# A change to a kernel

A Trainium2 kernel in raw Bass. Each change is traced through the code before it is run; then its result is given, and at the end why.

## The inputs

From the reference program:

~~~python
D_MODEL = 1024
BATCH = 1
SEQ = 256
DEPTH = 2
D_FF = 2816
EPS = 1e-6
FOURIER_GROUPS = 8
FOURIER_GROUP_DIM = 128
FOURIER_WIDTH = FOURIER_GROUPS * FOURIER_GROUP_DIM
DIL_PAIRS = ((128, 1), (512, 4), (2048, 16))
DIL_HEADS_PER_GROUP = 2
DIL_HEAD_DIM = 64
DIL_HEADS = DIL_HEADS_PER_GROUP * len(DIL_PAIRS)
DIL_WIDTH = DIL_HEADS * DIL_HEAD_DIM
DIL_OUT_WIDTH = DIL_HEADS_PER_GROUP * DIL_HEAD_DIM
DIFF_HEADS = 4
DIFF_HEAD_DIM = 64
DIFF_QK_WIDTH = DIFF_HEADS * 2 * DIFF_HEAD_DIM
DIFF_V_DIM = 2 * DIFF_HEAD_DIM
DIFF_V_WIDTH = DIFF_HEADS * DIFF_V_DIM
SUBLN_EPS = 1e-5
Q_BLOCK = 128
IN_WIDTH = FOURIER_WIDTH + 3 * DIL_WIDTH + 2 * DIFF_QK_WIDTH + DIFF_V_WIDTH
N_BRANCHES = 3
NUM_BUCKETS = 32
MAX_DISTANCE = 1024
N_BIAS_HEADS = DIL_HEADS + DIFF_HEADS
NEG_INF = -1e30
DEPTH_2 = 1
MOBA_HEADS = 8
MOBA_HEAD_DIM = 128
MOBA_WIDTH = MOBA_HEADS * MOBA_HEAD_DIM
MOBA_BLOCK = 256
MOBA_TOPK = 3
MOBA_QCHUNK = 32
ROPE_DIM = MOBA_HEAD_DIM // 4
ROPE_THETA = 500000.0
def setup_inputs(seed=0):
    out = dict(first_inputs(seed))
    for name, value in second_inputs(seed + 1).items():
        if name != "x":
            out[name + "_2"] = value
    return out
def setup_inputs(seed=0):
    import zlib
    import numpy as np
    out = dict(_drawn_inputs(seed))
    spreads = {}
    factors = {}
    for name, (base, spread) in spreads.items():
        noise = np.random.default_rng([zlib.crc32(name.encode()), seed]).standard_normal(out[name].shape)
        drawn = base * np.exp(spread * noise) if base else spread * noise
        out[name] = jnp.asarray(drawn.astype(out[name].dtype))
    for name, factor in factors.items():
        out[name] = (out[name] * factor).astype(out[name].dtype)
    return out
~~~

## The kernel

This version passes the check below. Parts that the changes do not touch are left out, as marked.

~~~python
import math
from contextlib import ExitStack
import concourse.bass as bass
from concourse import mybir
import numpy as np
F32 = mybir.dt.float32
U32 = mybir.dt.uint32
I32 = mybir.dt.int32
F32R = mybir.dt.float32r
ALU = mybir.AluOpType
ACT = mybir.ActivationFunctionType
AX = mybir.AxisListType
P = 128
TOK = 256
TT = TOK // P
D = 1024
DC = D // P
LAYERS = 2
D_FF = 2816
FF_TILES = D_FF // P
UNIT = DC * P
TILE_UNITS = 3
TILE = TILE_UNITS * UNIT
RING = 4
BUFS = 4
EPS1, EPS2, SUBLN_EPS = 1e-6, 1e-5, 1e-5
# ... lines 27 to 42 left out
OUTS = DC // 2
# ... lines 44 to 50 left out
MOE_RING = DC
EXPERT_TILES = EXPERTS * DC + 4
EXTRA = 4
# ... lines 54 to 60 stand in the diff
ADA_COLS = 3
STARTS = (0, 75, 152)
MQK0, LOW0, GQK0, GR0, GV0, SG0, SOUT0 = 8, 24, 25, 33, 41, 49, 81
# ... lines 64 to 75 left out
LAYER_LAST = [{t: max(k for k in range(LU) if layer_place(l, k)[0] == t) for t in {layer_place(l, k)[0] for k in range(LU)}} for l in range(LAYERS)]
SECOND_LAST = {t: max(k for k in range(SU) if second_place(k)[0] == t) for t in {second_place(k)[0] for k in range(SU)}}
GLA_UNITS = ((34, 35, 36), (37, 38), (39, 40), (41, 42), (43, 44), (45, 46), (47, 48), ())
LP_FFN1, LP_MIX, LP_FFN2, LP_BGATE, LP_SUBLN, LP_LAMI, LP_LAM = 0, 8, 16, 24, 48, 49, 51
LP = 56
(C_X, C_GFIN, C_BADA, C_N1, C_GLAB, C_GLAN, C_BMERGE, C_N2, C_NF) = (0, 8, 16, 64, 72, 76, 78, 94, 102)
COLS = 112
K_ID, K_ONES, K_EPS, KONST = 0, 128, 384, 392
# ... lines 84 to 91 left out
AT_BIAS, AT_RING, AT_UNITS, AT_HS, AT_REST = 4384, 9504, 21792, 29984, 34080
SBUF_BASE, SBUF_FLOATS = 16512, 53208
def build(nc, stream, experts, x_in, konst_in, cpad_in, layer_in, lam_in, cols_in, relb_in, onehot_in, konst1_in,
          konst2_in, bias_rows, out):
    with ExitStack() as ctx:
# ... lines 97 to 101 left out
        def sem(name):
            return ctx.enter_context(nc.semaphore(name))
        x = sb("x", AT_X, [P, DC, TOK])
        small = sb("small", AT_SMALL, [P, 64])
        mod = sb("mod", AT_MOD, [P, ADA])
        modgain = sb("modgain", AT_MODGAIN, [P, 2 * DC])
        cols = sb("cols", AT_COLS, [P, COLS])
        konst = sb("konst", AT_KONST, [P, KONST])
        both_gain = sb("both_gain", AT_LP, [P, DC])
        both_weight = sb("both_weight", AT_LP + DC, [P, DC])
        cpad = sb("cpad", AT_CPAD, [P, DC, 32])
        lp_all = sb("lp_all", AT_LPALL, [P, LAYERS, LP])
# ... lines 114 to 116 left out
        ring = sb("ring", AT_RING, [P, RING, TILE])
        u_hi = [sb(f"u_hi{i}", AT_UNITS + 2 * i * UNIT, [P, UNIT], F32R) for i in range(BUFS)]
# ... lines 119 to 121 left out
        sq = rest("sq", 0, DC, TOK)
# ... lines 123 to 140 left out
        S = [rest(f"S{i}", 11520 + 768 * i, 768) for i in range(3)]
# ... lines 142 to 214 left out
        slots += [sb("slot4", AT_UNITS + 3 * TILE, [P, TILE])]
        slots += [sb(f"slot{5 + j}", AT_UNITS + j * TILE, [P, TILE]) for j in range(3)]
# ... lines 217 to 220 left out
        std_tok = small[:, 32:34]
        rtok2 = small[:, 34:36]
        ysum = small[:, 40:42]
        ystd = small[:, 44:46]
        yrec = small[:, 46:48]
        rtok = small[:, 16:18]
        osum = small[:, 48:56]
        ps = ctx.enter_context(nc.psum_tensor("ps", [P, 8, 512], F32))
        ident = konst[:, K_ID:K_ID + P]
        ones = konst[:, K_ONES:K_ONES + P]
        ones_tok = konst[:, K_ONES:K_ONES + TOK]
        eps_col = {EPS1: konst[:, K_EPS:K_EPS + 1], EPS2: konst[:, K_EPS + 1:K_EPS + 2]}
        one_col = konst[:, K_EPS + 2:K_EPS + 3]
# ... lines 234 to 237 left out
        before = konst2[:, K2_BEFORE:K2_BEFORE + P]
# ... lines 239 to 253 left out
        SSUM, DOWN = 2, 4
        FIRST_VALUES, SECOND_VALUES = (4, 5, 6, 7), (2, 3, 5, 7)
        VEC_BANKS = (2, 3, 4, 5)
        FSUM = 7
# ... lines 258 to 260 left out
        tile_landed = [sem(f"tile_landed{i}") for i in range(RING)]
        unit_started, unit_hi, unit_lo = sem("unit_started"), sem("unit_hi"), sem("unit_lo")
# ... lines 263 to 266 left out
        rel_landed, konst1_landed, konst2_landed = sem("rel_landed"), sem("konst1_landed"), sem("konst2_landed")
        cpad_ready = sem("cpad_ready")
        lam_landed, cpad_landed = sem("lam_landed"), sem("cpad_landed")
        xt_ready = sem("xt_ready")
        vec_ready, vec_taken = sem("vec_ready"), sem("vec_taken")
# ... lines 272 to 278 stand in the diff
        qk_ready = sem("qk_ready")
        qk_taken, gates_scaled = sem("qk_taken"), sem("gates_scaled")
        gate_ready, gate_moved, up_ready, up_moved = sem("gate_ready"), sem("gate_moved"), sem("up_ready"), sem("up_moved")
# ... lines 282 to 331 left out
        def buffer_of(l, k):
            return k % BUFS if l == LAYERS else layer_buffer(k)
        def place_of(l, k):
            t, pos = second_place(k) if l == LAYERS else layer_place(l, k)
# ... lines 336 to 340 left out
        def raw_unit(l, k):
            t, pos = place_of(l, k)
            return ring[:, t % RING, pos * UNIT:(pos + 1) * UNIT]
        IN_PART, OUT_PART = slice(0, 2 * DC * P), slice(2 * DC * P, TILE)
# ... lines 345 to 363 left out
        block = ctx.enter_context(nc.Block())
        @block.sync
        def _(sp):
# ... lines 367 to 375 stand in the diff
            sp.dma_start(lamv[:, :, :], lam_in).then_inc(lam_landed, 16)
            def wait_free(l, t):
                last = SECOND_LAST if l == LAYERS else LAYER_LAST[l]
                if t in last:
                    sp.wait_ge(unit_lo, unit_count(l, last[t]))
                else:
                    sp.wait_ge(ada_used, ADA_PLACES.index((l, t)) + 1)
            for t in range(RING, STARTS[LAYERS] + RING):
                l = 1 if t - RING >= STARTS[1] else 0
                wait_free(l, t - RING - STARTS[l])
                sp.dma_start(ring[:, t % RING, :], stream[t]).then_inc(tile_landed[t % RING], 16)
# ... lines 387 to 390 left out
            for t in range(RING, ST):
                wait_free(LAYERS, t - RING)
                sp.dma_start(ring[:, t % RING, :], stream[STARTS[LAYERS] + t]).then_inc(tile_landed[t % RING], 16)
                if t == ST - 4:
                    sp.wait_ge(gates_ready, LAYERS * DC + 2)
                    extra_rows(1)
                    extra_columns(1)
            def first_expert_tile(j):
                part = IN_PART if j < 4 else slice(0, TILE)
                sp.dma_start(slot(j)[:, part], experts[j][:, part]).then_inc(moe_landed[j], 16)
            wait_free(LAYERS, ST - RING)
            first_expert_tile(0)
            sp.wait_ge(gates_ready, LAYERS * DC + DC)
            first_expert_tile(4)
            sp.wait_ge(ys_ready, LAYERS * DC + DC)
            extra_rows(0)
            extra_columns(0)
            for j in range(1, RING):
                wait_free(LAYERS, ST - RING + j)
                first_expert_tile(j)
            sp.wait_ge(out_ready, LAYERS * OUTS + OUTS)
# ... lines 412 to 419 left out
            def expert_pass(p):
                for j in range(4):
                    sp.wait_ge(hid_ready, p * (EXPERTS * PAIRS) + j // 2 + 1)
# ... lines 423 to 433 left out
                with sp.Fori(2, EXPERTS - 1) as e:
                    rest_of_tiles(e, slice(0, TILE))
# ... lines 436 to 450 left out
            for t in range(TT):
                sp.wait_ge(out_made, t + 1)
                sp.dma_start(out[t * P:(t + 1) * P, :], y_tok[:, t, :]).then_inc(tokens_moved, 16)
# ... lines 454 to 460 stand in the diff
                heads = slice(2 * g, 2 * g + 2) if g < DIL_GROUPS else slice(2 * g, BIAS_HEADS)
                pool.wait_ge(vec_taken, g + 1)
                n = heads.stop - heads.start
# ... lines 464 to 469 left out
            pool.wait_ge(scores_made, LAYERS * UNITS)
            pool.dma_start(konst2[:, :], konst2_in).then_inc(konst2_landed, 16)
            pool.wait_ge(out_ready, LAYERS * OUTS + OUTS)
# ... lines 473 to 479 left out
            diagonals(cols[:, C_NF:C_NF + DC])
        @block.scalar
        def _(a):
            def round_unit(l, k, g=0):
                t, pos = place_of(l, k)
                if pos == 0:
                    a.wait_ge(tile_landed[t % RING], landed_count(t, g))
                behind = 3 if l < LAYERS and FFN2 <= k < FFN2 + 3 else 4
                a.wait_ge(unit_started, l * LU + g * 12 + (k + 6 - behind))
                nc.scalar.activation(u_hi[buffer_of(l, k)][:, :], raw_unit(l, k), ACT.Copy).then_inc(unit_hi, 1)
            def next_unit(l, k):
                if k < LU:
                    round_unit(l, k)
                else:
                    assert place_of(l + 1, k - LU)[1] > 0
                    a.wait_ge(unit_started, l * LU + (k + 2))
                    nc.scalar.activation(u_hi[layer_buffer(k - LU)][:, :], raw_unit(l + 1, k - LU), ACT.Copy).then_inc(unit_hi, 1)
            def squares(q, sq=sq):
                for b in range(OUTS):
                    a.wait_ge(x_ready, q * OUTS + (b + 1))
                    nc.scalar.activation(sq[:, 2 * b:2 * b + 2, :], x[:, 2 * b:2 * b + 2, :], ACT.Square).then_inc(sq_ready, 1)
            def round_x(q, gain):
                for b in range(OUTS):
                    a.wait_ge(x_ready, q * OUTS + (b + 1))
                    for c in (2 * b, 2 * b + 1):
                        op = nc.scalar.activation(hs[:, c, 0, :], x[:, c, :], ACT.Copy, scale=lp_all[:, q // 3, gain + c:gain + c + 1])
                    op.then_inc(h_hi, 1)
                    nc.scalar.activation(sq[:, 2 * b:2 * b + 2, :], x[:, 2 * b:2 * b + 2, :], ACT.Square).then_inc(sq_ready, 1)
            def root(q, eps, bank=SSUM):
                a.wait_ge(ssum_ready, q + 1)
                nc.scalar.activation(std[:, 0:TOK], ps[:, bank, 0:TOK], ACT.Sqrt, bias=eps_col[eps],
                                     scale=1.0 / D).then_inc(std_ready, 1)
            def ffn(l, f):
                k0 = (FFN1, FFN2)[f]
                def move_gate(i, g=0):
                    a.wait_ge(gate_ready, f_count(l, f, i, g))
                    nc.scalar.activation(gu[:, (i - 1) % 4, 0, :], ps[:, 2 * (i % 2), TOK:2 * TOK], ACT.Copy).then_inc(gate_moved, 1)
                def move_up(i, g=0):
                    a.wait_ge(up_ready, f_count(l, f, i, g))
                    nc.scalar.activation(gu[:, (i - 1) % 4, 1, :], ps[:, 2 * (i % 2) + 1, TOK:2 * TOK], ACT.Copy).then_inc(up_moved, 1)
                def silu_of(i, g=0):
                    s = (i - 1) % 4
                    a.wait_ge(gu_scaled, f_count(l, f, i, g))
                    nc.scalar.activation(gu[:, s, 0, :], gu[:, s, 0, :], ACT.Silu).then_inc(silu_ready, 1)
                if l > 0 or f > 0:
                    round_x(l * 3 + 2 * f, (LP_FFN1, LP_FFN2)[f])
                if f == 1:
# ... lines 527 to 542 stand in the diff
                move_up(1)
                round_unit(l, k0 + 7)
                if l == 0 and f == 0:
                    a.wait_ge(cpad_landed, 16)
                    nc.scalar.activation(cpad[:, :, :], cpad[:, :, :], ACT.Silu).then_inc(cpad_ready, 1)
                with a.Fori(0, (FF_TILES - 2) // 4) as g:
                    for s in range(4):
                        kg = k0 + 5 + 3 * s
                        round_unit(l, kg + 3, g)
                        move_gate(2 + s, g)
                        round_unit(l, kg + 4, g)
                        silu_of(2 + s, g)
                        move_up(2 + s, g)
# ... lines 556 to 569 stand in the diff
                nc.scalar.activation(vecs[0:BIAS_HEADS, g, :], ps[0:BIAS_HEADS, VEC_BANKS[g], :], ACT.Copy).then_inc(vec_taken, 1)
# ... lines 571 to 585 stand in the diff
                def take_proj(r):
                    a.wait_ge(proj_ready, l * PROJ + r + 1)
                    half, t = divmod(r % 4, 2)
                    f = rtok[:, t:t + 1]
                    if r < 2:
                        nc.scalar.activation(vc[:, t, :], ps[:, 4 + t, :], ACT.Copy, scale=f).then_inc(proj_taken, 1)
                    elif r < 4:
                        nc.scalar.activation(vb[:, t, :], ps[:, 6 + t, 0:384], ACT.Copy, scale=f)
                        nc.scalar.activation(a_tok[:, t, 0:P], ps[:, 6 + t, 384:512], ACT.Copy, scale=f).then_inc(proj_taken, 1)
                    else:
                        n = 512 - half * P
                        nc.scalar.activation(a_tok[:, t, P + half * 512:P + half * 512 + n], ps[:, SECOND_VALUES[2 * half + t], 0:n],
                                             ACT.Copy, scale=f).then_inc(proj_taken, 1)
                for r in range(QK_CHUNKS):
                    round_unit(l, QK0 + r + 3)
                    if r == 1:
                        root(l * 3 + 1, EPS1)
                def exps(u):
                    a.wait_ge(max_ready, l * UNITS + u + 1)
                    cm, cs, su = C_MAX[u % 3], C_SUM[u % 3], S[u % 3]
                    if u < DIL_UNITS:
                        nc.scalar.activation(su[:, :], su[:, :], ACT.Exp, bias=small[:, cm:cm + 1], accum_out=small[:, cs:cs + 1]).then_inc(exp_ready, 1)
                    else:
                        for m in range(2):
                            half = su[:, m * TOK:(m + 1) * TOK]
                            e = nc.scalar.activation(half, half, ACT.Exp, bias=small[:, cm + m:cm + m + 1], accum_out=small[:, cs + m:cs + m + 1])
                        e.then_inc(exp_ready, 1)
                def take_pt(u):
                    a.wait_ge(pt_ready, l * UNITS + u + 1)
                    n = 768 if u < DIL_UNITS else 256
                    nc.scalar.activation(PT[:, u % 2, 0:n], ps[:, 4:6, :].rearrange("p a b -> p (a b)")[:, 0:n],
                                         ACT.Copy).then_inc(pt_taken, 1)
                for c in range(DC - 1):
                    round_unit(l, V10 + c + 3)
                    if c == 0:
                        a.wait_ge(lamdot_ready, l + 1)
                        nc.scalar.activation(small[:, 2:4], small[:, 0:2], ACT.Exp).then_inc(lamexp_ready, 1)
# ... lines 623 to 632 left out
                for u in range(UNITS + 1):
# ... lines 634 to 637 left out
                    for c in SPLIT_AT.get(u, ()):
                        round_unit(l, V20 + c)
# ... lines 640 to 643 left out
                    if w == DIL_UNITS - 1:
                        a.wait_ge(ob_ready, l + 1)
                        nc.scalar.activation(obs[:, 0, :], ps[:, 6, 0:TOK], ACT.Copy).then_inc(ob_hi, 1)
                    if w >= DIL_UNITS and w % 2 == 1:
                        hh = (w - DIL_UNITS) // 2
                        a.wait_ge(oc_ready, l * DIFF_HEADS + hh + 1)
                        nc.scalar.activation(oc[:, hh, :], ps[:, 6, 0:TOK], ACT.Copy).then_inc(oc_taken, 1)
                a.wait_ge(oc_taken, l * DIFF_HEADS + DIFF_HEADS)
                nc.scalar.activation(sq[:, 0:4, :], oc[:, :, :], ACT.Square).then_inc(osq_ready, 1)
                for r in range(6, PROJ):
                    take_proj(r)
                def take_sines(j):
                    a.wait_ge(dft2_ready, l * (FOURIER_GROUPS // 2) + j + 1)
                    pq = ps[:, 2 + j % 2, :].rearrange("p (a b) -> p a b", b=TOK)
                    nc.scalar.activation(fsin[:, j % 2, :, 0:P - 1], pq[:, :, COSINES:TOK], ACT.Copy).then_inc(sines_taken, 1)
                def round_four(j):
                    a.wait_ge(four_made, l * (FOURIER_GROUPS // 2) + j + 1)
                    nc.scalar.activation(fours[:, 2 * j:2 * j + 2, 0, :], fraw[:, j % 2, :, :], ACT.Copy).then_inc(four_hi, 1)
                for g in range(FOURIER_GROUPS):
                    a.wait_ge(dft1_ready, l * FOURIER_GROUPS + g + 1)
                    nc.scalar.activation(dft1[:, g % 2, :], ps[:, 4 + g % 2, 0:TOK], ACT.Copy).then_inc(dft1_taken, 1)
                    if g == 1:
                        a.wait_ge(ossum_ready, l + 1)
                        nc.scalar.activation(osum, osum, ACT.Sqrt, bias=eps_col[SUBLN_EPS], scale=1.0 / P).then_inc(ostd_ready, 1)
# ... lines 668 to 675 left out
                nc.scalar.activation(ocs[:, :, 0, :], ps[:, 0:2, :].rearrange("p a (b c) -> p (a b) c", c=TOK), ACT.Copy, scale=small[:, 6:7]).then_inc(oc_hi, 1)
                def round_merged(m):
                    a.wait_ge(merged_made, l * DC + m + 1)
                    nc.scalar.activation(ms[:, m, 0, :], mraw[:, m % 2, :], ACT.Copy).then_inc(merged_hi, 1)
# ... lines 680 to 695 left out
            L, Q = LAYERS, LAYERS * 3
            nc.scalar.activation(small[:, 36:37], one_col, ACT.Sqrt)
            for b in range(OUTS):
                a.wait_ge(x_ready, Q * OUTS + (b + 1))
                for c in (2 * b, 2 * b + 1):
                    op = nc.scalar.activation(sq[:, c, :], x[:, c, :], ACT.Square, scale=both_weight[:, c:c + 1])
                op.then_inc(sq_ready, 1)
            a.wait_ge(ssum_ready, Q + 1)
            nc.scalar.activation(std[:, 0:TOK], ps[:, SSUM, 0:TOK], ACT.Sqrt, bias=eps_both, scale=1.0 / D).then_inc(std_ready, 1)
# ... lines 705 to 707 left out
            def take_pair(r, bank, dst, scale=1.0):
                a.wait_ge(proj_ready, L * PROJ + r + 1)
                nc.scalar.activation(dst, ps[:, bank, :].rearrange("p (a b) -> p a b", b=TOK), ACT.Copy, scale=scale).then_inc(proj_taken, 1)
            def take_tok(r, bank, dst):
                a.wait_ge(proj_ready, L * PROJ + r + 1)
                nc.scalar.activation(dst, ps[:, bank, :], ACT.Copy).then_inc(proj_taken, 1)
# ... lines 714 to 717 left out
            for b in range(OUTS):
                nc.scalar.activation(sq_plain[:, 2 * b:2 * b + 2, :], x[:, 2 * b:2 * b + 2, :], ACT.Square).then_inc(sq_ready, 1)
            for c in range(DC - 2, DC):
                round_unit(L, c + 3)
            a.wait_ge(ssum_ready, Q + 2)
            nc.scalar.activation(std[:, TOK:2 * TOK], ps[:, SSUM, 0:TOK], ACT.Sqrt, bias=eps_col[EPS1], scale=1.0 / D).then_inc(std_ready, 1)
# ... lines 724 to 731 left out
            nc.scalar.activation(glow[0:RANK, :], ps[0:RANK, 6, 0:TOK], ACT.Copy).then_inc(proj_taken, 1)
# ... lines 733 to 745 left out
            for u in range(HEADS + 3):
# ... lines 747 to 749 left out
                if 2 <= u < HEADS + 2:
                    a.wait_ge(pt_ready, U0 + u - 1)
                    nc.scalar.activation(mPT[:, u % 2, :], ps[:, 4, 0:384], ACT.Copy).then_inc(pt_taken, 1)
                if u >= 3:
                    a.wait_ge(oa_ready, u - 2)
                    nc.scalar.activation(oas[:, u - 3, 0, :], ps[:, 6 + (u - 3) % 2, 0:TOK], ACT.Copy).then_inc(oa_hi, 1)
# ... lines 756 to 760 left out
                if u == 9:
                    a.wait_ge(sp_ready, 4)
                    nc.scalar.activation(gtmp[:, :], gtmp[:, :], ACT.Ln, bias=one_col).then_inc(sp_ready, 1)
# ... lines 764 to 789 left out
            for i in range(OUTS):
                a.wait_ge(go_ready, i + 1)
                nc.scalar.activation(sq[:, 2 * i:2 * i + 2, :], ps[:, 4 + i, :].rearrange("p (a b) -> p a b", b=TOK), ACT.Square).then_inc(osq_ready, 1)
            def round_merged2(m):
                a.wait_ge(merged_made, L * DC + m + 1)
                nc.scalar.activation(ms2[:, m, 0, :], mraw2[:, m % 2, :], ACT.Copy).then_inc(merged_hi, 1)
# ... lines 796 to 802 left out
            def root_heads(i):
                a.wait_ge(ossum_ready, L + i + 1)
                nc.scalar.activation(std[:, i * 512:(i + 1) * 512], ps[:, i, :], ACT.Sqrt, bias=eps_col[EPS2], scale=1.0 / GLA_DV).then_inc(ostd_ready, 1)
            def round_go(i):
                a.wait_ge(go_made, i + 1)
                nc.scalar.activation(gos[:, 2 * i:2 * i + 2, 0, :], go[:, 2 * i:2 * i + 2, :], ACT.Copy).then_inc(go_hi, 1)
# ... lines 809 to 819 left out
            for m in range(2, DC):
                k0 = SG0 + 4 * m
# ... lines 822 to 832 left out
            nc.scalar.activation(rlog[:, :], ps[:, 0, 0:TOK], ACT.Copy).then_inc(route_taken, 1)
            a.wait_ge(ssum_ready, Q + 3)
            nc.scalar.activation(std_tok, ps[:, 6, 0:TT], ACT.Sqrt, bias=eps_col[EPS2], scale=1.0 / D).then_inc(std_ready, 1)
            def take_htok(i):
                half, t = divmod(i, TT)
                a.wait_ge(htok_ready, i + 1)
                nc.scalar.activation(h_tok[:, t, half * 512:half * 512 + 512], ps[:, 2 + i, :], ACT.Copy, scale=rtok2[:, t:t + 1]).then_inc(htok_taken, 1)
            a.wait_ge(rstd_ready, Q + 3)
# ... lines 841 to 850 left out
            nc.scalar.activation(total[:, :], ps[:, 1, 0:EXPERTS], ACT.Copy).then_inc(route_taken, 1)
            a.wait_ge(route_ready, 3)
            nc.scalar.activation(wtT[:, :], ps[:, 1, 0:TOK], ACT.Copy).then_inc(route_taken, 1)
            a.wait_ge(rows_ready, 2)
            for i, bank in enumerate((0, 7)):
                nc.scalar.activation(gate_rows[:, i * 512:(i + 1) * 512], ps[:, bank, :], ACT.Copy).then_inc(rows_taken, 1)
            for i, bank in enumerate((0, 7)):
                part = slice(i * CAP, (i + 1) * CAP)
                nc.scalar.activation(gate_half[part, :], ps[part, bank, :], ACT.Copy).then_inc(rows_taken, 1)
            a.wait_ge(flags_ready, 1)
            again = a.value_load(flags[0:1, 1:2], min_val=0, max_val=1)
            def take_places(n, b):
                a.wait_ge(placeT_ready, n + 1)
                nc.scalar.activation(placeT[:, b, :], ps[:, 5, 0:TOK], ACT.Copy).then_inc(placeT_taken, 1)
            def take_hidden(n, j):
                a.wait_ge(hid_ready, n * PAIRS + (j + 1))
                nc.scalar.activation(hid_tok[:, j % 2, :], ps[:, j % 2, 0:2 * P], ACT.Copy).then_inc(htok_copied, 1)
            def expert_step(n, j, b, last=False):
                a.wait_ge(glu_ready, n * PAIRS + (j + 1))
# ... lines 870 to 896 left out
            for i in range(2):
                nc.scalar.activation(norm_rows[:, i * 512:(i + 1) * 512], ps[:, (2, 5)[i], :], ACT.Copy).then_inc(rows_taken, 1)
# ... lines 899 to 905 left out
            nc.scalar.activation(squared[:, :], y_tok[:, 0, :], ACT.Square, accum_out=ysum[:, 0:1]).then_inc(ssum_ready, 1)
            a.wait_ge(ssum_ready, Q + 5)
            nc.scalar.activation(ystd, ysum, ACT.Sqrt, bias=eps_col[EPS2], scale=1.0 / D).then_inc(std_ready, 1)
        @block.vector
        def _(v):
            step = Steps(v, dve_step)
            L, Q = LAYERS, LAYERS * 3
            known = ADA_ROUNDS[2] * ADA_COLS
            def low_unit(l, k, g=0):
                v.wait_ge(unit_hi, unit_count(l, k, g))
                after = l < LAYERS and k >= LU
                raw = raw_unit(l + 1, k - LU) if after else raw_unit(l, k)
                b = layer_buffer(k - LU) if after else buffer_of(l, k)
                nc.vector.tensor_tensor(u_lo[b][:, :], raw, u_hi[b][:, :].bitcast(F32), ALU.subtract).then_inc(unit_lo, 1)
# ... lines 920 to 923 left out
            def sum_squares(q):
                v.wait_ge(sq_ready, q * OUTS + OUTS)
                for n in (4, 2):
                    step(nc.vector.tensor_tensor(sq[:, 0:n, :], sq[:, 0:n, :], sq[:, n:2 * n, :], ALU.add))
                nc.vector.tensor_tensor(sqsum[:, :], sq[:, 0, :], sq[:, 1, :], ALU.add).then_inc(sqsum_ready, 1)
# ... lines 929 to 933 left out
            def low_x(q, gain, b):
                v.wait_ge(h_hi, q * OUTS + (b + 1))
                for c in (2 * b, 2 * b + 1):
                    op = nc.vector.scalar_tensor_tensor(out=hs[:, c, 1, :], in0=x[:, c, :], scalar=lp_all[:, q // 3, gain + c:gain + c + 1],
                                                        in1=hs[:, c, 0, :].bitcast(F32), op0=ALU.mult, op1=ALU.subtract)
                op.then_inc(h_ready, 1)
            def update(add, q, gain):
                for b in range(OUTS):
                    add(b).then_inc(x_ready, 1)
                    if gain is not None and b > 0:
                        low_x(q, gain, b - 1)
                if gain is not None:
                    low_x(q, gain, OUTS - 1)
            def turn_ada(n, bank):
                v.wait_ge(ada_used, n + 1)
                i = n - max((r for r in (0, *ADA_ROUNDS) if r <= n))
                nc.vector.transpose(adaT[:, i * 384:(i + 1) * 384], ps[:, bank, 0:384]).then_inc(ada_row, 1)
            def take_ada(r, bank):
                first, end = (0, *ADA_ROUNDS)[r] * ADA_COLS, ADA_ROUNDS[r] * ADA_COLS
                v.wait_ge(ada_cols, r + 1)
                nc.vector.tensor_copy(mod[:, first:end], ps[:, bank, 384:384 + end - first]).then_inc(ada_taken, 1)
            def modulate(known):
                v.wait_ge(ada_taken, 3)
                step(nc.vector.tensor_tensor(mod[:, 0:known], mod[:, 0:known], cols[:, C_BADA:C_BADA + known], ALU.add))
                for n, (sc, w) in enumerate(((DC, C_N1), (4 * DC, C_N2))):
                    step(nc.vector.scalar_tensor_tensor(out=modgain[:, n * DC:(n + 1) * DC], in0=mod[:, sc:sc + DC], scalar=1.0,
                                                        in1=cols[:, w:w + DC], op0=ALU.add, op1=ALU.mult))
                step(nc.vector.tensor_tensor(both_gain[:, :], modgain[:, 0:DC], cols[:, C_GFIN:C_GFIN + DC], ALU.mult))
            def ffn(l, f, gain):
                k0 = (FFN1, FFN2)[f]
                def made(i, g, n):
                    return (f_count(l, f, i, g) - 1) * 5 + n
                def gate_of(i, g=0):
                    s = (i - 1) % 4
                    v.wait_ge(gate_moved, f_count(l, f, i, g))
                    nc.vector.tensor_tensor(gu[:, s, 0, :], ps[:, 2 * (i % 2), 0:TOK], gu[:, s, 0, :], ALU.add).then_inc(act_made, 1)
                    v.wait_ge(act_made, made(i, g, 1))
                    if i == 0:
                        recip_std(l * 3 + 2 * f)
                    nc.vector.tensor_tensor(gu[:, s, 0, :], gu[:, s, 0, :], rstd[:, 0:TOK], ALU.mult).then_inc(gu_scaled, 1)
                def act_of(i, g=0):
                    s = (i - 1) % 4
                    v.wait_ge(silu_ready, f_count(l, f, i, g))
                    nc.vector.tensor_tensor(gu[:, s, 0, :], gu[:, s, 0, :], rstd[:, 0:TOK], ALU.mult).then_inc(act_made, 1)
                    v.wait_ge(up_moved, f_count(l, f, i, g))
                    nc.vector.tensor_tensor(gu[:, s, 1, :], ps[:, 2 * (i % 2) + 1, 0:TOK], gu[:, s, 1, :], ALU.add).then_inc(act_made, 1)
                    v.wait_ge(act_made, made(i, g, 3))
                    nc.vector.tensor_tensor(gu[:, s, 1, :], gu[:, s, 0, :], gu[:, s, 1, :], ALU.mult).then_inc(act_made, 1)
                    v.wait_ge(act_made, made(i, g, 4))
                    nc.vector.tensor_copy(acts[:, s, 0, :], gu[:, s, 1, :]).then_inc(act_made, 1)
                    v.wait_ge(act_made, made(i, g, 5))
                    nc.vector.tensor_tensor(acts[:, s, 1, :], gu[:, s, 1, :], acts[:, s, 0, :].bitcast(F32), ALU.subtract).then_inc(act_ready, 1)
# ... lines 986 to 1003 stand in the diff
                low_unit(l, k0 + 7)
                with v.Fori(0, (FF_TILES - 2) // 4) as g:
                    for s in range(4):
                        kg = k0 + 5 + 3 * s
                        low_unit(l, kg + 3, g)
                        gate_of(2 + s, g)
                        low_unit(l, kg + 4, g)
                        act_of(2 + s, g)
                        low_unit(l, kg + 5, g)
                if l == LAYERS - 1 and f == 1:
                    modulate(known)
                low_unit(l, k0 + 68)
# ... lines 1016 to 1023 left out
            for i in range(OUTS):
                v.wait_ge(xt_ready, i + 1)
                nc.vector.tensor_copy(x[:, 2 * i:2 * i + 2, :], ps[:, 4 + i, :].rearrange("p (a b) -> p a b", b=TOK)).then_inc(x_ready, 1)
            v.wait_ge(par_landed, 16)
# ... lines 1028 to 1043 stand in the diff
                ffn(l, 0, LP_MIX)
                for r in range(QK_CHUNKS):
                    if r == 0:
                        for i in range(2):
                            turn_ada(8 * l + i, 3 - 2 * i)
                    low_unit(l, QK0 + r + 3)
                    if r == 0:
                        sum_squares(l * 3 + 1)
                    if r == 1:
                        recip_std(l * 3 + 1)
                    if r == 2:
                        v.wait_ge(lam_landed, 16)
                        step(nc.vector.tensor_copy(lamt[:, :], lamv[:, l, :]))
                        for i in range(2):
                            q, k = lamt[:, i * 2 * DH:i * 2 * DH + DH], lamt[:, i * 2 * DH + DH:(i + 1) * 2 * DH]
                            op = nc.vector.tensor_tensor_reduce(lam_terms[:, i, :], q, k, 1.0, 0.0, ALU.mult, ALU.add, small[:, i:i + 1])
# ... lines 1060 to 1068 left out
                    if r == 3:
                        take_ada(l, 3)
                def set_lambda():
                    v.wait_ge(lamexp_ready, l + 1)
                    step(nc.vector.tensor_scalar(small[:, 6:7], lp_all[:, l, LP_SUBLN:LP_SUBLN + 1], lp_all[:, l, LP_LAMI + 1:LP_LAMI + 2], None, ALU.mult))
                    step(nc.vector.tensor_scalar(small[:, 5:6], small[:, 2:3], lp_all[:, l, LP_LAMI:LP_LAMI + 1], None, ALU.add))
                    step(nc.vector.tensor_tensor(small[:, 4:5], small[:, 3:4], small[:, 5:6], ALU.subtract))
                def scores(u):
# ... lines 1077 to 1094 left out
                    if u < DIL_UNITS:
                        op = nc.vector.tensor_reduce(small[:, c:c + 1], S[u % 3][:, :], AX.X, ALU.max, negate=True)
                    else:
                        op = nc.vector.tensor_reduce(small[:, c:c + 2], dst, AX.X, ALU.max, negate=True)
# ... lines 1099 to 1147 left out
                nc.vector.tensor_reduce(osum, sq[:, 0:4, :].rearrange("p a (b c) -> p (a b) c", c=P), AX.X, ALU.add).then_inc(ossum_ready, 1)
# ... lines 1149 to 1191 left out
                def add(b):
                    v.wait_ge(out_ready, l * OUTS + b + 1)
# ... lines 1194 to 1219 left out
            v.wait_ge(sq_ready, (Q + 1) * OUTS + OUTS)
            for n in (4, 2):
                step(nc.vector.tensor_tensor(sq_plain[:, 0:n, :], sq_plain[:, 0:n, :], sq_plain[:, n:2 * n, :], ALU.add))
            nc.vector.tensor_tensor(sqsum[:, :], sq_plain[:, 0, :], sq_plain[:, 1, :], ALU.add).then_inc(sqsum_ready, 1)
# ... lines 1224 to 1228 left out
            v.wait_ge(std_ready, Q + 2)
            nc.vector.reciprocal(rstd[:, TOK:2 * TOK], std[:, TOK:2 * TOK]).then_inc(rstd_ready, 1)
            v.wait_ge(rstd_ready, Q + 2)
            for c in range(DC):
                op = nc.vector.scalar_tensor_tensor(out=x[:, c, :], in0=x[:, c, :], scalar=cols[:, C_GFIN + c:C_GFIN + c + 1],
                                                    in1=rstd[:, TOK:2 * TOK], op0=ALU.mult, op1=ALU.mult)
                if c % 2:
                    op.then_inc(x_ready, 1)
# ... lines 1237 to 1258 left out
            for u in range(HEADS + 4):
                if u < HEADS:
# ... lines 1261 to 1268 left out
                    nc.vector.tensor_reduce(small[:, c + 1:c + 2], mS[u % 3][:, 128:384], AX.X, ALU.max, negate=True).then_inc(max_ready, 1)
                    low_unit(L, GQK0 + u + 3)
                if 1 <= u <= HEADS:
# ... lines 1272 to 1276 left out
                    nc.vector.tensor_scalar(su[:, 128:384], su[:, 128:384], small[:, cr + 1:cr + 2], None, ALU.mult).then_inc(probs_ready, 1)
# ... lines 1278 to 1382 left out
            for m in range(2, DC):
                k0 = SG0 + 4 * m
# ... lines 1385 to 1396 left out
            for b in range(OUTS):
                v.wait_ge(out_ready, L * OUTS + b + 1)
                add_gated(2 * b, SECOND_OUT[b], 0, 2)
                add_gated(2 * b + 1, SECOND_OUT[b], 1, 2).then_inc(x_ready, 1)
                if b == 2:
                    v.wait_ge(sq_ready, (Q + 2) * OUTS + 3)
# ... lines 1403 to 1413 left out
            v.wait_ge(std_ready, Q + 3)
            nc.vector.reciprocal(rtok2, std_tok).then_inc(rstd_ready, 1)
            v.wait_ge(rstd_ready, Q + 3)
# ... lines 1417 to 1462 left out
            def expert_step(p, e, j, b, after=True, places=True, last=False):
                n = p * EXPERTS + e
                moe.base, moe.k = before_experts + p * (EXPERTS * MOE_STEPS + 1) + 1 + e * MOE_STEPS, 2 * j + (1 if j > 1 and not last else 0)
                v.wait_ge(turned, n * PAIRS + (j + 1))
# ... lines 1467 to 1473 left out
                v.wait_ge(glu_ready, n * PAIRS + (j + 1))
                moe(nc.vector.tensor_scalar(lin[:, j % 2, :, :], lin[:, j % 2, :, :], -LIMIT, 1.0, ALU.max, ALU.add))
                moe(nc.vector.tensor_tensor(lin[:, j % 2, :, :], lin[:, j % 2, :, :], glu[:, j % 2, :, :], ALU.mult))
                v.wait_ge(esig_ready, n * PAIRS + (j + 1))
# ... lines 1478 to 1526 left out
            with v.If(again > 0):
                with v.Fori(1, PASSES) as p:
                    needed = v.value_load(flags[0:1, bass.ds(p, 1)], min_val=0, max_val=1)
                    with v.If(needed > 0):
                        moe.base, moe.k = before_experts + p * (EXPERTS * MOE_STEPS + 1) - 1, 0
# ... lines 1532 to 1537 left out
            nc.vector.tensor_tensor_reduce(h_tok[:, 1, :], y_tok[:, 1, :], y_tok[:, 1, :], 1.0, 0.0, ALU.mult, ALU.add, ysum[:, 1:2]).then_inc(ssum_ready, 1)
            v.wait_ge(rows_taken, 6)
            v.wait_ge(std_ready, Q + 4)
            nc.vector.reciprocal(yrec, ystd).then_inc(rstd_ready, 1)
            v.wait_ge(rstd_ready, Q + 4)
# ... lines 1543 to 1546 left out
        def _(pe):
            mm_ = nc.tensor.matmul
            def sums(q, sq=sq):
                for c in range(DC):
                    if c % 2 == 0:
                        pe.wait_ge(sq_ready, q * OUTS + (c // 2 + 1))
# ... lines 1553 to 1559 stand in the diff
                if begin:
                    mm.then_inc(unit_started, 1)
                mm_(dst, hi, x_lo, start=False, stop=False, skip_group_check=True)
                return mm_(dst, lo, x_hi, start=False, stop=last, skip_group_check=True)
            def unit(l, k, g=0):
                pe.wait_ge(unit_lo, unit_count(l, k, g))
# ... lines 1566 to 1601 left out
                            mm.then_inc(proj_ready, 1)
            def ffn(l, f):
                k0 = (FFN1, FFN2)[f]
# ... lines 1605 to 1610 stand in the diff
                    pe.wait_ge(act_ready, f_count(l, f, i, g))
                    hi, lo = unit(l, k, g)
                    for m in range(DC):
# ... lines 1614 to 1621 left out
                        ada_tile(first_ada + i, 2 + i)
                    pe.wait_ge(ada_row, first_ada)
                up_gate(0, k0)
# ... lines 1625 to 1631 stand in the diff
                    pe.wait_ge(vec_taken, 2)
                else:
                    pe.wait_ge(ada_row, first_ada + 2)
                up_gate(1, k0 + 2)
                if l == 0 and f == 0:
                    pe.wait_ge(vec_taken, 4)
                if l == LAYERS - 1 and f == 1:
                    pe.wait_ge(ada_taken, 3)
                down(0, k0 + 4, first=True)
                with pe.Fori(0, (FF_TILES - 2) // 4) as g:
                    for s in range(4):
                        up_gate(2 + s, k0 + 5 + 3 * s, g)
                        down(1 + s, k0 + 7 + 3 * s, g)
                down(FF_TILES - 1, k0 + 65, last=True)
            def ada_tile(n, bank):
                l, tile = ADA_PLACES[n]
                tile = STARTS[l] + tile
                pe.wait_ge(tile_landed[tile % RING], landed_count(tile))
                w = ring[:, tile % RING, :].rearrange("p (a b) -> p a b", b=384)
# ... lines 1651 to 1662 left out
            for i in range(OUTS):
# ... lines 1664 to 1668 left out
                mm.then_inc(xt_ready, 1)
            def bias_vector(g):
                mm_(ps[0:BIAS_HEADS, VEC_BANKS[g], :], relb[0:BUCKETS + 1, :], onehot[0:BUCKETS + 1, g, :], start=True, stop=True).then_inc(vec_ready, 1)
# ... lines 1672 to 1677 stand in the diff
                    pe.wait_ge(cpad_ready, 1)
                for i in range(2):
                    ada_tile(8 * l + i, 3 - 2 * i)
                for r in range(QK_CHUNKS // 2):
# ... lines 1682 to 1691 left out
                    if r == 0:
                        sum_partitions(l * 3 + 1)
# ... lines 1694 to 1752 left out
                for u in range(UNITS + 1):
# ... lines 1754 to 1759 left out
                    for c in VALUES_AT.get(u, ()):
                        project_tok(l, V20 + c, c, SECOND_VALUES, (512, 384), c == DC - 1)
                    if u + DIL_UNITS < UNITS:
# ... lines 1763 to 1769 stand in the diff
                    if half == 0 and j >= 2:
                        pe.wait_ge(four_made, l * (FOURIER_GROUPS // 2) + j - 1)
                    at = half * TOK
# ... lines 1773 to 1794 left out
                def branch(m, at, dst, src, chunks):
                    for c in range(chunks):
                        n = 37 * m + at + c
                        if n % DC == 0:
                            pe.wait_ge(unit_lo, unit_count(l, G0 + n // DC))
# ... lines 1800 to 1836 left out
            L, Q = LAYERS, LAYERS * 3
            ada_tile(14, 3)
            sums(Q)
            ada_tile(15, 0)
            R0 = L * PROJ
            for c in range(DC):
# ... lines 1843 to 1849 stand in the diff
                if i >= 2:
                    pe.wait_ge(roped, i - 1)
                pe.wait_ge(proj_taken, R0 + 5 + i)
# ... lines 1853 to 1989 left out
            pe.wait_ge(go_taken, OUTS)
            mm_(ps[:, 7, 0:EXPERTS], ones, shift_w[:, :], start=True, stop=True).then_inc(base_ready, 1)
# ... lines 1992 to 2018 left out
            pe.wait_ge(x_ready, (Q + 2) * OUTS + 2)
            turn_x(0)
            turn_x(1)
            pe.wait_ge(x_ready, (Q + 2) * OUTS + 4)
# ... lines 2023 to 2026 left out
            pe.wait_ge(sq_ready, (Q + 2) * OUTS + OUTS)
# ... lines 2028 to 2031 left out
            mm.then_inc(ssum_ready, 1)
# ... lines 2033 to 2038 left out
            def rows(half, bank):
                mm_(ps[:, bank, :], ones, diag[:, half * 4:half * 4 + 4, :], start=True, stop=True).then_inc(rows_ready, 1)
# ... lines 2041 to 2084 left out
            def turn(n, j, first=False):
                pe.wait_ge(htok_copied, n * PAIRS + (j + 1))
                if not first:
                    pe.wait_ge(glu_ready, n * PAIRS + j)
# ... lines 2089 to 2091 left out
            def expert_out(p, e, j, first=False, last=False):
                n = p * EXPERTS + e
                pe.wait_ge(eact_ready, n * PAIRS + (j + 1))
# ... lines 2095 to 2261 left out
def lay_out(i):
# ... lines 2263 to 2315 left out
    cols = np.concatenate([columns(i[n]) for n in ("c_2", "g_final", "b_ada_2", "norm1_w_2", "gla_gate_b_2", "gla_norm_w_2", "b_merge_2",
                                                   "norm2_w_2", "final_norm_w_2")], 1)
    cols = np.pad(cols, ((0, 0), (0, COLS - cols.shape[1])))
# ... lines 2319 to 2348 left out
~~~

## The check

Each version is built for the chip and then run in the instruction-level simulator with its race detector on. The run must end, and the outputs must be finite and agree with the reference within bounds. A version can fail by a data race, a semaphore race, a deadlock, NaN or inf, wrong values, a read of memory that it has not written, or a refusal by the build. The simulator fills memory that was never written with NaN and refuses most reads of bytes that still belong to an earlier tile.

## Change 1, to the kernel above

~~~diff
--- before.py
+++ after.py
@@ -54,7 +54,7 @@
 PAIRS = DC // 2
 CAP = 64
 PASSES = TOK // CAP
-LAYER_STEPS, MOE_STEPS = 47, 2 * PAIRS + 1
+LAYER_STEPS, MOE_STEPS = 45, 2 * PAIRS + 1
 ALPHA, LIMIT = 1.702, 7.0
 FFN1, QK0, V10, V20, G0, OUT0, FFN2 = 0, 66, 80, 88, 96, 133, 141
 LU = 207
@@ -272,7 +272,7 @@
         rows_written, bias_landed = sem("rows_written"), sem("bias_landed")
         x_ready = sem("x_ready")
         sq_ready, ssum_ready, std_ready = sem("sq_ready"), sem("ssum_ready"), sem("std_ready")
-        sqsum_ready = sem("sqsum_ready")
+        sqsum_ready, first_landed, cols_landed = sem("sqsum_ready"), sem("first_landed"), sem("cols_landed")
         h_hi, h_ready, rstd_ready = sem("h_hi"), sem("h_ready"), sem("rstd_ready")
         h2_made, h2_hi, h2_ready = sem("h2_made"), sem("h2_hi"), sem("h2_ready")
         rtok_ready, rtok_taken = sem("rtok_ready"), sem("rtok_taken")
@@ -367,9 +367,10 @@
             sp.dma_start(konst[:, :], konst_in).then_inc(konst_landed, 16)
             sp.dma_start(x_tok[:, :, :], x_in.rearrange("(t p) d -> p t d", p=P)).then_inc(tokens_moved, 16)
             sp.dma_start(lp_all[:, :, :], layer_in).then_inc(par_landed, 16)
+            sp.dma_start(ring[:, 0, 0:UNIT], stream[0][:, 0:UNIT]).then_inc(first_landed, 16)
             sp.dma_start(relb[0:BUCKETS + 1], relb_in).then_inc(rel_landed, 16)
             sp.dma_start(onehot[0:BUCKETS + 1], onehot_in).then_inc(rel_landed, 16)
-            sp.dma_start(ring[:, 0, :], stream[0]).then_inc(tile_landed[0], 16)
+            sp.dma_start(ring[:, 0, UNIT:TILE], stream[0][:, UNIT:TILE]).then_inc(tile_landed[0], 16)
             for s in range(1, RING):
                 sp.dma_start(ring[:, s, :], stream[s]).then_inc(tile_landed[s], 16)
             sp.dma_start(cpad[:, :, :], cpad_in).then_inc(cpad_landed, 16)
@@ -454,7 +455,7 @@
             sp.wait_ge(tokens_moved, (1 + TT) * 16)
         @block.gpsimd
         def _(pool):
-            pool.dma_start(cols[:, :], cols_in).then_inc(konst1_landed, 16)
+            pool.dma_start(cols[:, :], cols_in).then_inc(cols_landed, 16)
             pool.wait_ge(tile_landed[0], 16)
             pool.dma_start(konst1[:, :], konst1_in).then_inc(konst1_landed, 16)
             for g in range(4):
@@ -527,16 +528,25 @@
                     round_unit(l, k0 + 2)
                 round_unit(l, k0 + 3)
                 move_gate(0)
-                round_unit(l, k0 + 4)
-                move_up(0)
                 if l == 0 and f == 0:
+                    root(0, EPS1, FSUM)
+                    a.wait_ge(unit_lo, 2)
+                    nc.scalar.activation(both_weight[:, :], both_weight[:, :], ACT.Sqrt)
+                    take_vec(0)
+                    take_vec(1)
+                    nc.scalar.activation(small[:, 36:37], one_col, ACT.Silu)
+                    move_up(0)
+                    silu_of(0)
+                    round_unit(l, k0 + 4)
                     take_vec(2)
                     take_vec(3)
-                root(l * 3 + 2 * f, EPS1, FSUM)
-                if l == 0 and f == 0:
-                    nc.scalar.activation(both_weight[:, :], both_weight[:, :], ACT.Sqrt)
-                round_unit(l, k0 + 5)
-                silu_of(0)
+                    round_unit(l, k0 + 5)
+                else:
+                    round_unit(l, k0 + 4)
+                    move_up(0)
+                    root(l * 3 + 2 * f, EPS1, FSUM)
+                    round_unit(l, k0 + 5)
+                    silu_of(0)
                 move_gate(1)
                 round_unit(l, k0 + 6)
                 silu_of(1)
@@ -556,14 +566,16 @@
                         round_unit(l, kg + 5, g)
                 next_unit(l, k0 + 68)
             a.wait_ge(konst_landed, 16)
-            nc.scalar.activation(small[:, 36:37], one_col, ACT.Copy)
+            nc.scalar.activation(small[:, 36:37], one_col, ACT.Sqrt)
             def first_hi(b):
                 a.wait_ge(x_ready, b + 1)
                 for c in (2 * b, 2 * b + 1):
                     op = nc.scalar.activation(hs[:, c, 0, :], x[:, c, :], ACT.Copy, scale=lp_all[:, 0, LP_FFN1 + c:LP_FFN1 + c + 1])
                 op.then_inc(h_hi, 1)
+            def first_squares(b):
+                nc.scalar.activation(sq[:, 2 * b:2 * b + 2, :], x[:, 2 * b:2 * b + 2, :], ACT.Square).then_inc(sq_ready, 1)
             def first_unit(k):
-                a.wait_ge(tile_landed[0], 16)
+                a.wait_ge(first_landed if k == 0 else tile_landed[0], 16)
                 nc.scalar.activation(u_hi[k][:, :], ring[:, 0, k * UNIT:(k + 1) * UNIT], ACT.Copy).then_inc(unit_hi, 1)
             def take_vec(g):
                 a.wait_ge(vec_ready, g + 1)
@@ -571,15 +583,13 @@
             a.wait_ge(par_landed, 16)
             first_hi(0)
             first_unit(0)
-            first_hi(1)
+            a.wait_ge(xt_ready, OUTS)
+            for b in range(1, OUTS):
+                first_hi(b)
+                first_squares(b - 1)
+            first_squares(OUTS - 1)
             first_unit(1)
-            first_hi(2)
-            first_hi(3)
             first_unit(2)
-            take_vec(0)
-            take_vec(1)
-            a.wait_ge(x_ready, OUTS)
-            squares(0)
             for l in range(LAYERS):
                 ffn(l, 0)
                 round_x(l * 3 + 1, LP_MIX)
@@ -986,18 +996,23 @@
                 if f == 1:
                     low_unit(l, k0 + 2)
                 if l == 0 and f == 0:
+                    gate_of(0)
                     low_unit(l, k0 + 3)
-                sum_squares(l * 3 + 2 * f)
-                if l > 0 or f > 0:
-                    for i in range(2):
-                        turn_ada((6 if f == 0 else 4 + 8 * l) + i, 2 + i)
-                    low_unit(l, k0 + 3)
-                low_unit(l, k0 + 4)
-                if l == LAYERS - 1 and f == 1:
-                    take_ada(2, 6)
-                gate_of(0)
-                low_unit(l, k0 + 5)
-                act_of(0)
+                    act_of(0)
+                    low_unit(l, k0 + 4)
+                    low_unit(l, k0 + 5)
+                else:
+                    sum_squares(l * 3 + 2 * f)
+                    if l > 0 or f > 0:
+                        for i in range(2):
+                            turn_ada((6 if f == 0 else 4 + 8 * l) + i, 2 + i)
+                        low_unit(l, k0 + 3)
+                    low_unit(l, k0 + 4)
+                    if l == LAYERS - 1 and f == 1:
+                        take_ada(2, 6)
+                    gate_of(0)
+                    low_unit(l, k0 + 5)
+                    act_of(0)
                 gate_of(1)
                 low_unit(l, k0 + 6)
                 act_of(1)
@@ -1028,16 +1043,14 @@
             def first_low(k):
                 v.wait_ge(unit_hi, k + 1)
                 nc.vector.tensor_tensor(u_lo[k][:, :], ring[:, 0, k * UNIT:(k + 1) * UNIT], u_hi[k][:, :].bitcast(F32), ALU.subtract).then_inc(unit_lo, 1)
-            low_x(0, LP_FFN1, 0)
             first_low(0)
-            low_x(0, LP_FFN1, 1)
-            first_low(1)
-            low_x(0, LP_FFN1, 2)
-            low_x(0, LP_FFN1, 3)
-            first_low(2)
-            v.wait_ge(konst1_landed, 2 * 16)
+            for b in range(OUTS):
+                low_x(0, LP_FFN1, b)
+            v.wait_ge(cols_landed, 16)
             step(nc.vector.tensor_tensor(both_weight[:, :], cols[:, C_GFIN:C_GFIN + DC], cols[:, C_GFIN:C_GFIN + DC], ALU.mult))
             step(nc.vector.tensor_scalar(both_weight[:, :], both_weight[:, :], EPS2, None, ALU.add))
+            first_low(1)
+            first_low(2)
             first_k = step.k
             for l in range(LAYERS):
                 step.base, step.k = l * LAYER_STEPS, first_k
@@ -1553,7 +1566,7 @@
                     mm = mm_(ps[:, SSUM, 0:TOK], ones, sq[:, c, :], start=c == 0, stop=c == DC - 1)
                 mm.then_inc(ssum_ready, 1)
             def sum_partitions(q, bank=SSUM):
-                pe.wait_ge(sqsum_ready, q + 1)
+                pe.wait_ge(sqsum_ready, q)
                 mm_(ps[:, bank, 0:TOK], ones, sqsum[:, :], start=True, stop=True).then_inc(ssum_ready, 1)
             def products(dst, hi, lo, x_hi, x_lo, first, last, begin=False):
                 mm = mm_(dst, hi, x_hi, start=first, stop=False, skip_group_check=True)
@@ -1605,6 +1618,9 @@
                 def up_gate(i, k, g=0):
                     bank = 2 * (i % 2)
                     project_wide(l, k, bank, hs, g, h_count=l * 12 + (8 * f + 1) if i == 0 else None).then_inc(gate_ready, 1)
+                    if i == 0 and l == 0 and f == 0:
+                        first_sums(2)
+                        first_sums(3)
                     project_wide(l, k + 1, bank + 1, hs, g).then_inc(up_ready, 1)
                 def down(i, k, g=0, first=False, last=False):
                     a = (i - 1) % 4
@@ -1625,7 +1641,8 @@
                 if l == 0 and f == 0:
                     bias_vector(2)
                     bias_vector(3)
-                sum_partitions(l * 3 + 2 * f, FSUM)
+                if l > 0 or f > 0:
+                    sum_partitions(l * 3 + 2 * f, FSUM)
                 if l == LAYERS - 1 and f == 1:
                     ada_sums(2, 6)
                 if l == 0 and f == 0:
@@ -1672,6 +1689,15 @@
             pe.wait_ge(rel_landed, 2 * 16)
             bias_vector(0)
             bias_vector(1)
+            def first_sums(b):
+                pe.wait_ge(sq_ready, b + 1)
+                for c in (2 * b, 2 * b + 1):
+                    mm = mm_(ps[:, FSUM, 0:TOK], ones, sq[:, c, :], start=c == 0, stop=c == DC - 1)
+                if b == OUTS - 1:
+                    mm.then_inc(ssum_ready, 1)
+            pe.wait_ge(x_ready, OUTS)
+            first_sums(0)
+            first_sums(1)
             for l in range(LAYERS):
                 ffn(l, 0)
                 if l == 0:
@@ -1763,7 +1789,7 @@
                         logits(u + DIL_UNITS)
                     if u > DIL_UNITS:
                         weighted_values(u - 1)
-                pe.wait_ge(konst1_landed, 2 * 16)
+                pe.wait_ge(konst1_landed, 16)
                 def dft_channels(g):
                     pe.wait_ge(dft1_taken, l * FOURIER_GROUPS + g + 1)
                     j, half = divmod(g, 2)
@@ -1843,7 +1869,7 @@
                 project_tok(L, c, c, FIRST_VALUES, (512, 512), c == DC - 1, h_count=c + 1)
                 if c == 4:
                     ada_sums(3, 3)
-            pe.wait_ge(sqsum_ready, Q + 1)
+            pe.wait_ge(sqsum_ready, Q)
             mm_(ps[:, SSUM, 0:TOK], ones, sqsum[:, :], start=True, stop=True).then_inc(ssum_ready, 1)
             pe.wait_ge(konst2_landed, 16)
             def turn_pair(i):
~~~

### Trace

1. Hunks in order.
- `LAYER_STEPS` 47 → 45: base of the `dve_step` counts per layer.
- New semaphores `first_landed`, `cols_landed`.
- Sync: tile 0 is split; `ring[:, 0, 0:UNIT]` signals `first_landed`, the rest signals `tile_landed[0]`.
- Pool: the `cols` load moves from `konst1_landed` to `cols_landed`.
- ScalarE `ffn(0,0)`: reordered; new `a.wait_ge(unit_lo, 2)` before the `both_weight` Sqrt; `take_vec(0..1)` move in; a new Silu writes `small[:, 36:37]`.
- ScalarE prologue: Sqrt into `small[:, 36:37]`; `first_squares` replaces `squares(0)`; new `xt_ready` wait.
- VectorE `ffn(0,0)`: no `sum_squares(0)`; reordered. Prologue: `both_weight` is written before `first_low(1)`.
- TensorE: `first_sums` into bank `FSUM` = 7; `sqsum_ready` waits lowered by one; `konst1_landed` wait 32 → 16.

2. Step counts. `sum_squares` holds two `step` calls. Before, each layer ran three of them, six steps. Now layer 0 runs two (q = 1, 2) and layer 1 still runs three (q = 3, 4, 5). With `step.base = l * LAYER_STEPS`, layer 0 makes 45 steps, so layer 1's base of 45 is right. Does a base after layer 1 use `LAYERS * LAYER_STEPS`? That would be 90 against a true 92. `modulate` already adds four steps to layer 1 only, so the layers were unequal before and the later base cannot be the plain product. The lines that form it are left out.

3. `sqsum_ready`. `sum_squares(q)` increments once. With q = 0 gone, the value after `sum_squares(q)` is q: 1 at q = 1, 3 at q = 3, 5 at q = 5. `sum_partitions(q)` waits for q. The `sq_plain` sum brings it to 6 = Q, matching `pe.wait_ge(sqsum_ready, Q)`. `ssum_ready` gets its first increment from `first_sums(3)`, so `root(0)` waiting for 1 and all later counts hold.

4. DMA semaphores. `konst1_landed` now has one DMA; the printed TensorE wait is 16, the full count. `cols_landed` and `first_landed` each carry one DMA waited at 16. `tile_landed[0]` still gains 16 for tile 0. `first_low(0)` reads `ring[:, 0, 0:UNIT]` after `unit_hi` ≥ 1, raised by `first_unit(0)` behind `first_landed`. `first_low(1)`, `(2)` follow `unit_hi` 2, 3, behind `tile_landed[0]`. The refill of slot 0 waits on `unit_lo` for the tile's last unit, downstream of both DMAs. The removed VectorE wait also covered `konst1` for any later VectorE readers; the lines that might hold those are left out.

5. `first_squares(b)` has no wait of its own. It reads `x[:, 2b:2b+2]`. `first_squares(0)` follows `first_hi(1)`, whose wait is `x_ready` ≥ 2; `first_squares(2)` follows `first_hi(3)` with `x_ready` ≥ 4; `first_squares(3)` is covered by the same wait. Does `sq` share bytes with `x_tok`? The layout is left out, but `a.wait_ge(xt_ready, OUTS)` puts every write to `sq` after the last transposing matmul has completed.

6. Bank 7. The prologue copies `ps[:, 4 + i, :]`, i = 0..3, so bank 7 holds transposed x. `pe.wait_ge(x_ready, OUTS)` precedes `first_sums(0)`, and the fourth increment rides on the copy out of bank 7. The group runs c = 0 with `start`, c = 1..3, then the gate projection in bank 0, then c = 4..7 with `stop` at 7. The Trainium skill page "PSUM — Partial Sum Buffer" says a first matmul clears written-bits only in its own bank, so bank 0's group leaves bank 7's intact. Each `first_sums(b)` waits `sq_ready` ≥ b + 1. The next TensorE write to bank 7, `down(0)`, waits `act_ready`, which follows `recip_std(0)` and so `root(0)`.

7. Progress through `ffn(0,0)`. Gate projection needs `unit_lo` ≥ 1 and `h_ready`: `first_low(0)` needs `first_unit(0)`, and `low_x(0..3)` need `first_hi(0..3)`, all early on ScalarE. `round_unit(0, 3)` waits `unit_started` ≥ 3 + 6 − 4 = 5, unchanged and met by unit 0 as before. Then `move_gate(0)`, and `root(0)` needs `first_sums(3)`, whose `sq_ready` = 4 precedes. `take_vec(0..1)` need `vec_ready` 1, 2 from the prologue. The up projection needs `unit_lo` ≥ 2 from `first_low(1)`, which needs only `cols_landed` and `unit_hi` 2. `gate_of(0)` needs `gate_moved` and `std_ready`; `low_unit(3)` has `unit_hi` 4; `silu_of(0)` needs `gu_scaled` from `gate_of(0)`; `act_of(0)` needs `silu_ready`, `up_moved`, both before `round_unit(0, 4)` on ScalarE. That call waits `unit_started` ≥ 6, unit 1. `take_vec(2..3)` need `bias_vector(2..3)`, issued after `up_gate(0)`. `round_unit(0, 5)` waits for 7, unit 2: TensorE passes `vec_taken` ≥ 2 and `unit_lo` ≥ 3. `down(0)` needs `vec_taken` 4, `act_ready` 1, `unit_lo` 5. No cycle appears. `unit_hi` and `unit_lo` still rise in order k = 0..5.

8. Buffers. `round_unit(0, 4)` and `low_unit(0, 4)` overwrite buffer 0 after unit 1 has started; the Trainium skill page "TensorE: Matmul & The Clock Gate" states that matmuls complete in program order, so unit 0's reads are over.

9. Vector banks 2, 3. `up_gate(1)` writes banks 2 and 3 after `pe.wait_ge(vec_taken, 2)`, which now fires later but still guards them. Banks 4, 5: `bias_vector(2..3)` follow `x_ready` ≥ 4; `down(0)` follows `vec_taken` ≥ 4.

10. `both_weight`. VectorE writes it in two `step` calls after `cols_landed`, then `first_low(1)` raises `unit_lo` to 2. ScalarE's Sqrt waits `unit_lo` ≥ 2, an increment attached to an instruction after the stepped writes. The body of `Steps` is left out. `first_k` still includes these two steps.

11. `small[:, 36:37]`. It is written by the prologue Sqrt and again by the new Silu, both on ScalarE. Are two writes from one engine unordered? No one reads the cell. Between them ScalarE waits on `unit_lo` ≥ 2, which depends on `unit_hi` = 2 from `first_unit(1)`, a ScalarE instruction after the Sqrt in a strict FIFO queue. The later Sqrt at the second stage is separated by many such round trips. `one_col` is covered by `konst_landed`; fp32 SBUF operands with Sqrt and Silu are legal on ScalarE.

12. `gu` slot 3. `move_gate(0)` writes half 0, `gate_of(0)` follows `gate_moved`, `silu_of(0)` follows `gu_scaled`; `move_up(0)` writes half 1, read after `up_moved`. `sq` is next written by `round_x(1)`, behind `x_ready` ≥ 5, long after `first_sums(3)`.

13. Weighing. Counts, banks and progress close on printed lines. Open points lie in left-out code: the step base after layer 1 and other readers of `konst1`. The riskiest new access is `first_sums(0)` writing bank 7 while x is copied out of it, closed by `pe.wait_ge(x_ready, OUTS)`. The version is expected to pass.

Verdict before the run: it passes the check (chance of passing: 77 in 100).

### Result

The version passed the check.

## Why change 1 passed

A near version failed with a data race:

~~~text
RaceCondition: Single-core race (core 0)
WRITE(sq_73) without proper synchronization with prior op READ(x_tok_85) which is PE instruction #13, but this WRITE is only synchronized with PE instructions through #12.
Prior Instruction I-7034 :  PE Matmult out=[dt.float32@ps_set+3584:[[4096, 128], [1, 128]]] in=[dt.float32@konst_54_set:[[392, 128], [1, 128]], dt.float32@x_tok_85_set+768:[[2048, 128], [1, 128]]] start_tensor_calc=True stop_tensor_calc=True is_transpose=True tile_size=(128, 128) tile_position=(0, 0) 
[cut]
~~~

From that version to this one:

~~~diff
--- before.py
+++ after.py
@@ -531,4 +531,5 @@
                 if l == 0 and f == 0:
                     root(0, EPS1, FSUM)
+                    a.wait_ge(unit_lo, 2)
                     nc.scalar.activation(both_weight[:, :], both_weight[:, :], ACT.Sqrt)
                     take_vec(0)
@@ -583,4 +584,5 @@
             first_hi(0)
             first_unit(0)
+            a.wait_ge(xt_ready, OUTS)
             for b in range(1, OUTS):
                 first_hi(b)
@@ -1788,5 +1790,5 @@
                     if u > DIL_UNITS:
                         weighted_values(u - 1)
-                pe.wait_ge(konst1_landed, 2 * 16)
+                pe.wait_ge(konst1_landed, 16)
                 def dft_channels(g):
                     pe.wait_ge(dft1_taken, l * FOURIER_GROUPS + g + 1)
~~~

The exposed place was the earlier squaring. `first_squares(0)` now runs straight after `first_hi(1)`, whose own wait is only `x_ready` ≥ 2. That count covers the first two copies out of PSUM, which follow `xt_ready` 1 and 2. It says nothing about the transposes of rounds 2 and 3, which still read `x_tok`.

The near version's message shows that `sq` and `x_tok` share bytes: `WRITE(sq_73)` against `READ(x_tok_85)`. The read is TensorE instruction #13, a transpose at `x_tok_85_set+768` into `ps_set+3584`. That is 7 × 512, so bank 7, round i = 3, chunk 768 / 128 = 6. The write was ordered only through #12, which fits three rounds of four transposes. The message is cut before the writer. It is likely `first_squares(1)`, which follows `first_hi(2)` and its wait `x_ready` ≥ 3.

The line that closes this is `a.wait_ge(xt_ready, OUTS)`. The fourth increment rides on the last transpose, and it is waited for before any `first_squares`. In the earlier kernel `a.wait_ge(x_ready, OUTS)` before `squares(0)` gave the same protection, and this change removed it.

The rule is that engines are ordered only through semaphores, as the Trainium skill page "Trainium Architecture — The Big Picture" states. The overlap itself comes from the message, since the layout is left out. The simulator pass settles nothing about the chip.

The trace in hindsight. Step 2's "true 92" is false: it leaves out the four `modulate` steps that the same step names, which bring the two layers to 45 + 47 + 4 = 96 on its own count. Step 5 decided it: it asked whether `sq` shares bytes with `x_tok` and closed the question with `a.wait_ge(xt_ready, OUTS)`. The near version's message confirms the overlap, which step 5 could only suspect from left-out layout lines. The pass settles, for the checker, the step base after layer 1 (step 2) and other readers of `konst1` (step 4). Steps 2 and 10 rested on the unprinted `Steps`. Step 7's mapping of `unit_started` 5, 6, 7 to units 0, 1, 2 rested on an unprinted starting count. Step 13 ranked bank 7 as riskiest; the near version failed on the `sq` write, and no version without the bank 7 wait is shown.

To carry over. When a write to a hand-placed SBUF scratch buffer is moved earlier and its old wait is dropped, check whether those bytes still hold a staging buffer that another engine reads, and whether the remaining waits reach that engine's last read rather than only the data being consumed.
